# A change to a kernel

A Trainium2 kernel in raw Bass. Each change is traced through the code before it is run; then its result is given, and at the end why.

## The inputs

From the reference program:

~~~python
D_MODEL = 1024
BATCH = 1
SEQ = 2048
DEPTH = 2
DEC_BATCH = 1
DEC_SEQ = 64
PAST_LEN = 2048
F32 = jnp.float32
CHUNK = 64
Q_BLOCK = 128
EPS = 1e-6
N_EVEN = (DEPTH + 1) // 2
N_ODD = DEPTH // 2
H_A = 4
DK_A = 128
DV_A = 128
CONV_W = 4
H_B = 8
Q_LORA = 384
KV_LORA = 256
D_NOPE = 64
D_ROPE = 32
DV_B = 64
ROPE_THETA = 10000.0
H_C = 8
DK_C = 128
DV_C = 128
W_A = H_A * DV_A
W_B = H_B * DV_B
W_C = H_C * DV_C
QKV_A = H_A * (2 * DK_A + DV_A)
IN_E_SPLITS = (QKV_A, H_A, H_A, W_A, Q_LORA, KV_LORA + D_ROPE, W_B)
IN_E = QKV_A + 2 * H_A + W_A + Q_LORA + KV_LORA + D_ROPE + W_B
IN_O = 2 * H_C * DK_C + 2 * W_C
kernel_name = 'hybrid_streaming_gdn_mla_hgrn2_step'
_drawn_inputs = setup_inputs
def setup_inputs(seed: int = 0) -> dict:
    key = jax.random.key(seed)
    ks = jax.random.split(key, 32)
    D = D_MODEL
    def nrm(k, shape, s):
        return jax.random.normal(k, shape, F32) * s
    dt0 = jnp.exp(jax.random.uniform(ks[16], (N_EVEN, H_A), F32, math.log(1e-3), math.log(1e-1)))
    return {
        'x_prompt': nrm(ks[0], (BATCH, SEQ, D), 1.0),
        'x_sample': nrm(ks[1], (DEC_BATCH, DEC_SEQ, D), 1.0),
        'c_prompt': nrm(ks[2], (BATCH, D), 1.0),
        'c_sample': nrm(ks[3], (DEC_BATCH, D), 1.0),
        'cache_ckv': nrm(ks[4], (N_EVEN, DEC_BATCH, PAST_LEN, KV_LORA), 1.0),
        'cache_kr': nrm(ks[5], (N_EVEN, DEC_BATCH, PAST_LEN, D_ROPE), 1.0),
        'state_delta': nrm(ks[6], (N_EVEN, DEC_BATCH, H_A, DK_A, DV_A), 0.1),
        'state_conv': nrm(ks[7], (N_EVEN, DEC_BATCH, CONV_W - 1, QKV_A), 1.0),
        'state_hgrn': nrm(ks[8], (N_ODD, DEC_BATCH, H_C, DK_C, DV_C), 0.1),
        'w_ada': nrm(ks[9], (DEPTH, D, 3 * D), 0.5 * D ** -0.5),
        'b_ada': nrm(ks[10], (DEPTH, 3 * D), 0.01),
        'g_pre': 1.0 + nrm(ks[11], (DEPTH, D), 0.01),
        'g_post': 1.0 + nrm(ks[12], (DEPTH, D), 0.01),
        'w_in_e': nrm(ks[13], (N_EVEN, D, IN_E), D ** -0.5),
        'conv_w': nrm(ks[14], (N_EVEN, CONV_W, QKV_A), CONV_W ** -0.5),
        'a_log': jnp.log(jax.random.uniform(ks[15], (N_EVEN, H_A), F32, 1.0, 16.0)),
        'dt_bias': dt0 + jnp.log(-jnp.expm1(-dt0)),
        'g_norm_a': 1.0 + nrm(ks[17], (N_EVEN, DV_A), 0.01),
        'g_q': 1.0 + nrm(ks[18], (N_EVEN, Q_LORA), 0.01),
        'w_uq': nrm(ks[19], (N_EVEN, Q_LORA, H_B * (D_NOPE + D_ROPE)), Q_LORA ** -0.5),
        'g_kv': 1.0 + nrm(ks[20], (N_EVEN, KV_LORA), 0.01),
        'w_ukv': nrm(ks[21], (N_EVEN, KV_LORA, H_B * (D_NOPE + DV_B)), KV_LORA ** -0.5),
        'w_out_e': nrm(ks[22], (N_EVEN, W_A + W_B, D), (W_A + W_B) ** -0.5),
        'w_in_o': nrm(ks[23], (N_ODD, D, IN_O), D ** -0.5),
        'lb_logits': nrm(ks[24], (DEPTH, H_C * DK_C), 0.1),
        'g_norm_c': 1.0 + nrm(ks[25], (N_ODD, DV_C), 0.01),
        'w_out_o': nrm(ks[26], (N_ODD, W_C, D), W_C ** -0.5),
    }
def setup_inputs(seed=0):
    import zlib
    import numpy as np
    out = dict(_drawn_inputs(seed))
    spreads = {}
    factors = {'cache_ckv': 4.759,
     'cache_kr': 8.0,
     'state_hgrn': 33.696,
     'g_pre': 3.876,
     'g_post': 147.438,
     'g_norm_a': 200.0,
     'g_q': 48.417,
     'g_kv': 32.091,
     'g_norm_c': 200.0,
     'a_log': 2.97}
    for name, (base, spread) in spreads.items():
        noise = np.random.default_rng([zlib.crc32(name.encode()), seed]).standard_normal(out[name].shape)
        drawn = base * np.exp(spread * noise) if base else spread * noise
        out[name] = __import__('jax').numpy.asarray(drawn.astype(out[name].dtype))
    for name, factor in factors.items():
        out[name] = (out[name] * factor).astype(out[name].dtype)
    return out
~~~

## The kernel

This version passes the check below. Parts that the changes do not touch are left out, as marked.

~~~python
from contextlib import ExitStack
import concourse.bass as bass
from concourse import mybir
F32 = mybir.dt.float32
I32 = mybir.dt.int32
ALU = mybir.AluOpType
ACT = mybir.ActivationFunctionType
AX = mybir.AxisListType.X
P = 128
D = 1024
KD = D // P
SEQ = 2048
NT = SEQ // P
TILES = NT + 1
SAMPLE = NT
DEC = 64
CH = 64
PAST = 2048
EPS = 1e-6
# ... lines 20 to 22 left out
HB, NOPE, ROPE, DV = 8, 64, 32, 64
HQ = NOPE + ROPE
# ... lines 25 to 28 left out
LEVELS = (1, 2, 4, 8, 16, 32)
# ... lines 30 to 35 left out
        self.eng, self.sem, self.per, self.k = eng, sem, per, 0
# ... lines 37 to 48 left out
    def sb(name, shape, dt=F32):
        return ctx.enter_context(nc.sbuf_tensor(name, shape, dt))
# ... lines 51 to 53 left out
    def sem(name):
        sems.append(nc.alloc_semaphore(name))
        return sems[-1]
# ... lines 57 to 69 left out
    body(0, 0, 0, first=True)
# ... lines 71 to 77 left out
def last(t):
    return isinstance(t, int) and t == SAMPLE
# ... lines 80 to 83 left out
        sb, ps, sem = stage(nc, ctx)
# ... lines 85 to 87 left out
        rows = sb("rows", [2, 3 * D])
# ... lines 89 to 207 left out
        pool.tensor_tensor(rs[:, 0:1], ms[:, 0:1], keep["mhalf"][:, 0:1], ALU.pow).then_inc(S["x_rs"], 1)
# ... lines 209 to 236 left out
        sb, ps, sem = stage(nc, ctx)
# ... lines 238 to 254 left out
        ms = sb("a_ms", [P, 1])
        rs = sb("a_rs", [P, 1])
# ... lines 257 to 259 left out
        bank = [ps(f"a_p{i}") for i in range(6)]
        S = norm_sems(sem, "a")
        cs_in = [sem("a_cs_in0"), sem("a_cs_in1")]
        stored = [sem("a_stored0"), sem("a_stored1")]
        const_in = sem("a_const_in")
# ... lines 265 to 326 left out
                pool.tensor_tensor(rs2[:, :], ms2[:, :], keep["mhalf"][:, 0:2], ALU.pow).then_inc(lat_rs, 1)
# ... lines 328 to 427 left out
def bc(ap, n):
    return ap.unsqueeze(2).to_broadcast([ap.shape[0], ap.shape[1], n])
def over_heads(ap, h):
    return ap.unsqueeze(1).to_broadcast([ap.shape[0], h, ap.shape[1]])
# ... lines 432 to 434 left out
def delta(nc, io, keep, scr):
    H = HA
    with ExitStack() as ctx:
        sb, ps, sem = stage(nc, ctx)
# ... lines 439 to 448 left out
        qk, sq = sb("d_qk", [P, 2 * H, P]), sb("d_sq", [P, 2 * H, P])
        ss8, r8, qs8 = sb("d_ss8", [P, 8]), sb("d_r8", [P, 8]), sb("d_qs8", [P, 8])
        vb, kb, kd = sb("d_vb", [P, 2, H, P]), sb("d_kb", [P, 2, H, P]), sb("d_kd", [P, 2, H, P])
        qkT, qe = sb("d_qkT", [P, 2 * H, P]), sb("d_qe", [P, 2, H, P])
        M, MT, A = sb("d_M", [P, H, P]), sb("d_MT", [P, H, P]), sb("d_A", [P, 2, H, P])
        CT = sb("d_CT", [P, 2, 5, H, P])
        T, U, X = sb("d_T", [P, 2, H, P]), sb("d_U", [P, 2, H, P]), sb("d_X", [P, H, P])
        wT, u, vn = sb("d_wT", [P, H, P]), sb("d_u", [P, H, P]), sb("d_vn", [P, H, P])
        St = sb("d_S", [P, H, P])
        o, osq, gz = sb("d_o", [P, H, P]), sb("d_osq", [P, H, P]), sb("d_gz", [P, H, P])
        os4, or4 = sb("d_os4", [P, H]), sb("d_or4", [P, H])
        oT = sb("d_oT", [P, 2, H, P])
# ... lines 461 to 463 left out
        R = {n: sem("d_" + n) for n in names}
        CTs, Xs, Xo, YYs, TUs = sem("d_CTs"), sem("d_Xs"), sem("d_Xo"), sem("d_YYs"), sem("d_TUs")
        wSs, vns, kvs, Ss = sem("d_wSs"), sem("d_vns"), sem("d_kvs"), sem("d_Ss")
        in_, stored = [sem("d_in0"), sem("d_in1")], [sem("d_st0"), sem("d_st1")]
        z_in = [sem("d_z0"), sem("d_z1")]
        const_in, state_out, state_in, s0 = sem("d_const"), sem("d_s_out"), sem("d_s_in"), sem("d_s0")
        link, olink, plink, ea, qs_in = sem("d_link"), sem("d_olink"), sem("d_plink"), sem("d_ea"), sem("d_qs_in")
        block = ctx.enter_context(nc.Block())
        flat = lambda b: b.rearrange("p h t -> p (h t)")
        heads = lambda b: b[:, :].rearrange("p (h t) -> p h t", h=H)
        def state(ap):
            return ap.rearrange("h d e -> d h e")
# ... lines 476 to 492 left out
            def load_z(t, p, ahead=0):
                sp.dma_start(za[:, p, :], scr["z"][ahead:][t, :, 0:H * P]).then_inc(z_in[p], 16)
# ... lines 495 to 535 left out
                    ln.link(pool.tensor_tensor(r8[:, :], ss8[:, :], keep["mhalf"][:, :], ALU.pow))
# ... lines 537 to 543 left out
                    pool.tensor_tensor(or4[:, :], os4[:, :], keep["mhalf"][:, 0:H], ALU.pow).then_inc(R["or4"], 1)
# ... lines 545 to 553 left out
                    pool.tensor_tensor(T[:, p, :, :], over_heads(keep["ident"][:, :], H), T[:, p, :, :], ALU.subtract).then_inc(R["T1"], 1)
                    pool.wait_ge(R["MT_out"], a + 1)
                    ln.link(pool.tensor_tensor(U[:, p, :, :], MT[:, :, :], over_heads(keep["levels"][:, 0, :], H), ALU.mult))
                    pool.tensor_tensor(U[:, p, :, :], over_heads(keep["ident"][:, :], H), U[:, p, :, :], ALU.subtract).then_inc(R["U1"], 1)
# ... lines 558 to 645 left out
                def chunk(c):
                    lo, hi = c * CH, (c + 1) * CH
                    if c:
                        pe.wait_ge(Ss, t * 2 + 1)
                    elif not last(t):
                        pe.wait_ge(Ss, t * 2)
                    for h in range(H):
                        mm = pe.matmul(BS[lo:hi, h * P:(h + 1) * P], wT[:, h, lo:hi], St[:, h, :], start=True, stop=True)
                    mm.then_inc(wSs, 1)
                    for h in range(H):
                        pe.matmul(BO[lo:hi, h * P:(h + 1) * P], qe[:, p, h, lo:hi], St[:, h, :],
                                  start=h == 0, stop=False, skip_group_check=True)
                def into_state(c):
                    lo, hi = c * CH, (c + 1) * CH
                    pe.wait_ge(vns, t * 2 + c + 1)
                    if not (last(t) and c):
                        for h in range(H):
                            mm = pe.matmul(BS[:, h * P:(h + 1) * P], kd[lo:hi, p, h, :], vn[lo:hi, h, :], start=True, stop=True)
                        mm.then_inc(kvs, 1)
# ... lines 665 to 772 left out
                def update(c):
                    if not (last(t) and c):
                        dve.wait_ge(kvs, t * 2 + c + 1)
                        for h in range(H):
                            d = dve.scalar_tensor_tensor(out=St[:, h, :], in0=St[:, h, :], scalar=eS[:, p, h, c:c + 1],
                                                         in1=BS[:, h * P:(h + 1) * P], op0=ALU.mult, op1=ALU.add)
                        d.then_inc(Ss, 1)
# ... lines 780 to 842 left out
                    dve.tensor_scalar(os4[:, :], os4[:, :], 1.0 / P, EPS, ALU.mult, ALU.add).then_inc(R["os"], 1)
# ... lines 844 to 850 left out
                    dve.tensor_tensor(qe[:, p, :, :], qkT[:, 0:H, :], EB[:, :, :], ALU.mult).then_inc(R["qe"], 1)
# ... lines 852 to 854 left out
                    dve.tensor_tensor(A[:, p, :, :], heads(A0), Em[:, :, :], ALU.mult).then_inc(R["A"], 1)
# ... lines 856 to 859 left out
                    dve.tensor_tensor(o[:, :, :], o[:, :, :], bc(or4[:, :], P), ALU.mult).then_inc(R["normed"], 1)
                    dve.wait_ge(R["normed"], t + 1)
                    dve.tensor_tensor(o[:, :, :], o[:, :, :], gz[:, :, :], ALU.mult).then_inc(R["og"], 1)
# ... lines 863 to 867 left out
def keys(nc, io, keep, scr, kT, V, sample):
    G = 4
    tag = "ks" if sample else "kp"
    with ExitStack() as ctx:
        sb, ps, sem = stage(nc, ctx)
# ... lines 873 to 958 left out
        def _(act):
            f, n = drain(act, act.copy, 0, k_a), 0
            for g in range(N):
                tiles, rows = parts(g)
# ... lines 963 to 970 left out
        def _(dve):
# ... lines 972 to 974 left out
            for g in range(N):
                tiles, rows = parts(g)
# ... lines 977 to 981 left out
def attention(nc, io, keep, scr, kT, V, sample):
    tag = "s" if sample else "q"
    tiles = [SAMPLE] if sample else list(range(NT))
    with ExitStack() as ctx:
        sb, ps, sem0 = stage(nc, ctx)
        sem = lambda n: sem0(f"{tag}_{n}")
# ... lines 988 to 1006 left out
        q_in, z_in, stored = ([sem(n + "0"), sem(n + "1")] for n in ("q_in", "z_in", "st"))
# ... lines 1008 to 1011 left out
        scale = float(HQ) ** -0.5
        flat = sps[:, :, :].rearrange("p a b -> p (a b)")
# ... lines 1014 to 1036 left out
        after = lambda z: sizes[z.m + 1] if z.m + 1 < len(sizes) else None
# ... lines 1038 to 1046 left out
        def _(sp):
# ... lines 1048 to 1052 left out
            def load_z(m):
                sp.dma_start(zb[:, m % 2, :], scr["z"][tiles[m], :, 512:1024]).then_inc(z_in[m % 2], 16)
# ... lines 1055 to 1091 left out
        def _(pe):
            pe.wait_ge(w_in, 3 * 16)
            ident = keep["ident"]
# ... lines 1095 to 1117 left out
            def scores(z, h, p):
                pe.wait_ge(qc_r, h + (z.q0 + 1))
                for b in range(z.nb):
                    lo, hi = z.bank(b)
# ... lines 1122 to 1128 left out
            def step(z):
                more = after(z)
# ... lines 1131 to 1142 left out
                def product(h, b):
# ... lines 1144 to 1147 left out
                    for j in range(4 * b, min(4 * b + 4, z.kt)):
                        rows = min(P, z.n - j * P)
# ... lines 1150 to 1183 left out
        def _(act):
# ... lines 1185 to 1201 left out
            def exps(z, h, p):
                act.wait_ge(mx_r, h + (z.q0 + 1))
                for b in range(z.nb):
                    lo, hi = z.bank(b)
# ... lines 1206 to 1211 left out
            def step(z):
                more = after(z)
# ... lines 1214 to 1241 left out
        def _(dve):
# ... lines 1243 to 1253 left out
            def maxima(z, h, p):
                for b in range(z.nb):
                    lo, hi = z.bank(b)
# ... lines 1257 to 1265 left out
            def step(z):
                m, more = z.m, after(z)
                gate = zb[:, m % 2, :].rearrange("p (h e) -> p h e", h=HB)
# ... lines 1269 to 1294 left out
def gate_rows(nc, keep, layer, sb, sem, banks, gB, tag):
    dg = sb(f"{tag}_dg", [P, 2 * KD, P])
    diag, rows, got = sem(f"{tag}_diag"), sem(f"{tag}_rows"), sem(f"{tag}_got")
# ... lines 1298 to 1300 left out
            u = dve.tensor_scalar(dg[:, n, :], keep["ident"][:, :], keep["gg"][:, layer, c, k:k + 1], None, ALU.mult)
# ... lines 1302 to 1317 left out
def close_even(nc, io, keep, scr, w_ahead, ahead_in):
    with ExitStack() as ctx:
        sb, ps, sem = stage(nc, ctx)
# ... lines 1321 to 1326 left out
        ms, rs = sb("c_ms", [P, 1]), sb("c_rs", [P, 1])
        bank = [ps(f"c_b{i}") for i in range(4)]
        w_in, mm_r, y_r, ms_r, rs_r, yn, out = (sem("c_" + n) for n in ("w_in", "mm", "y", "ms", "rs", "yn", "out"))
        in_, stored = [sem("c_in0"), sem("c_in1")], [sem("c_st0"), sem("c_st1")]
# ... lines 1331 to 1357 left out
                pool.tensor_tensor(rs[:, :], ms[:, :], keep["mhalf"][:, 0:1], ALU.pow).then_inc(rs_r, 1)
# ... lines 1359 to 1398 left out
def in_odd(nc, io, keep, scr, w_ahead, ahead_in):
    with ExitStack() as ctx:
        sb, ps, sem = stage(nc, ctx)
# ... lines 1402 to 1410 left out
        ms, rs = sb("e_ms", [P, 1]), sb("e_rs", [P, 1])
        xps = [ps("e_x0"), ps("e_x1")]
        bank = [ps(f"e_p{i}") for i in range(4)]
# ... lines 1414 to 1419 left out
        flat = lambda b: b.rearrange("p h t -> p (h t)")
        part = lambda j, m: r[:, j, m * 512:(m + 1) * 512]
        @block.sync
        def _(sp):
# ... lines 1424 to 1428 left out
            def step(t, p, i):
# ... lines 1430 to 1433 left out
                sp.dma_start(scr["qkg"][t, :, 0:D], r[:, 0, :]).then_inc(st[0], 16)
                sp.wait_ge(k_r, t + 1)
                sp.dma_start(scr["qkg"][t, :, D:2 * D], r[:, 1, :]).then_inc(st[1], 16)
                sp.wait_ge(v_out, t * 2 + 2)
                sp.dma_start(scr["iz"][t, :, 0:D], r[:, 3, :]).then_inc(st[3], 16)
                sp.wait_ge(G_r, t + 1)
                sp.dma_start(scr["qkg"][t, :, 2 * D:3 * D], r[:, 2, :]).then_inc(st[2], 16)
                sp.wait_ge(a_out, t * 6 + 6)
                sp.dma_start(scr["iz"][t, :, D:2 * D], r[:, 4, :]).then_inc(st[4], 16)
            tiles_of(sp, step)
            for j in range(5):
                sp.wait_ge(st[j], TILES * 16)
# ... lines 1446 to 1453 left out
        def _(act):
# ... lines 1455 to 1457 left out
            def step(t, p, i):
# ... lines 1459 to 1462 left out
                drain(t, 2, flat(sg[:, 0:4, :]), ACT.Sigmoid)
                drain(t, 3, flat(sg[:, 4:8, :]), ACT.Sigmoid)
# ... lines 1465 to 1467 left out
                act.activation(flat(fg[:, :, :]), flat(fg[:, :, :]), ACT.Ln).then_inc(lf_r, 1)
# ... lines 1469 to 1500 left out
        def _(dve):
            def step(t, p, i):
# ... lines 1503 to 1506 left out
                for h in range(HC):
                    u = dve.tensor_scalar(fg[:, h, :], sg[:, h, :], keep["lb"][:, 1, h:h + 1], keep["lb"][:, 0, h:h + 1], ALU.mult, ALU.add)
# ... lines 1509 to 1511 left out
                dve.tensor_scalar(r[:, 1, :], flat(fg[:, :, :]), -1.0, 1.0, ALU.mult, ALU.add).then_inc(k_r, 1)
                if not last(t):
# ... lines 1514 to 1517 left out
                    dve.tensor_copy(part(3, n - 4), bank[n % 4][:, :]).then_inc(v_out, 1)
                dve.wait_ge(lf_r, t + 1)
                dve.wait_ge(st[2], t * 16)
                dve.tensor_tensor_scan(r[:, 2, :], flat(reset[:, :, :]), flat(fg[:, :, :]), 0.0, ALU.mult, ALU.add).then_inc(G_r, 1)
            dve.memset(reset[:, :, :], 1.0).then_inc(init, 1)
            dve.wait_ge(init, 1)
            dve.memset(reset[:, :, :].rearrange("p h (c t) -> p (h c) t", t=CH)[:, :, 0:1], 0.0).then_inc(init, 1)
            dve.wait_ge(init, 2)
            dve_norm(dve, 0, 0, 0)
            dve_hT(dve, 0, 0)
# ... lines 1528 to 1541 stand in the diff
        kdT, kd, qe = sb("h_kdT", [P, H, P]), sb("h_kd", [P, 2, H, P]), sb("h_qe", [P, 2, H, P])
        St = sb("h_S", [P, H, P])
        o, osq = sb("h_o", [P, H, P]), sb("h_osq", [P, H, P])
# ... lines 1545 to 1557 stand in the diff
        block = ctx.enter_context(nc.Block())
# ... lines 1559 to 1573 stand in the diff
                    sp.dma_start(io["y_sample"][0], y[0:DEC, :]).then_inc(stored, 16)
# ... lines 1575 to 1605 stand in the diff
            store_y(SAMPLE)
            sp.wait_ge(state_out, 32)
# ... lines 1608 to 1683 stand in the diff
            pe.wait_ge(const_in, 32)
            pe.wait_ge(init, 1)
# ... lines 1686 to 1790 stand in the diff
            dve.memset(KLv[:, :, :, :], 0.0)
            dve.memset(St[:, :, :], 0.0).then_inc(init, 1)
            dve.wait_ge(init, 1)
            def tail(u, p, i):
                dve.wait_ge(q_in[p], (i + 1) * 16)
                dve.wait_ge(R["kdt"], u)
                Gc = rq[:, p, 2, :, :].rearrange("p h (c t) -> p (h c) t", t=CH)
                dve.tensor_tensor(kdT[:, :, :].rearrange("p h (c t) -> p (h c) t", t=CH), Gc[:, :, CH - 1:CH].to_broadcast([P, 2 * H, CH]), Gc,
                                  ALU.subtract).then_inc(R["tail"], 1)
            def differences(u, p, n):
# ... lines 1801 to 1864 stand in the diff
                                         op0=ALU.mult, op1=ALU.mult).then_inc(R["yn"], 1)
                dve.wait_ge(R["yn"], t + 1)
                dve.tensor_tensor(y[:, :], y[:, :], xt[:, :], ALU.add).then_inc(R["out"], 1)
# ... lines 1868 to 1903 stand in the diff
        ("qkv", (TILES, P, NCT, P)), ("z", (TILES, P, D)), ("ba", (TILES, P, 8)), ("cq", (TILES, P, QL)),
        ("oa", (TILES, P, 512)), ("ob", (TILES, P, 512)), ("x1", (TILES, P, D)), ("qkg", (TILES, P, 3 * D)), ("iz", (TILES, P, 2 * D)))}
    with ExitStack() as ctx:
        keep = {n: ctx.enter_context(nc.sbuf_tensor("k_" + n, list(s), F32)) for n, s in (
            ("ident", (P, P)), ("cums", (P, P)), ("strict", (P, P)), ("blk", (P, P)), ("low1", (P, P)),
            ("levels", (P, 6, P)), ("ones", (P, P)), ("mhalf", (P, 8)), ("lb", (P, 2, KD)),
            ("mA", (P, 2, 2, KD)), ("mB", (P, 2, 2, KD)), ("gg", (P, 2, 2, KD)))}
        even = ExitStack()
        sb, _, sem = stage(nc, even)
        w_even, even_in = sb("w_even", [P, KD, IN_E]), sem("even_in")
        modulation(nc, io, keep, w_even, even_in)
        in_even(nc, io, keep, scr, w_even, even_in)
        even.close()
        delta(nc, io, keep, scr)
        with ExitStack() as kv:
            kT = kv.enter_context(nc.sbuf_tensor("kT", [P, HB, PAST + DEC], F32))
            V = kv.enter_context(nc.sbuf_tensor("V", [P, NT + 1, HB, DV + 1], F32))
            for sample in (False, True):
                keys(nc, io, keep, scr, kT, V, sample)
# ... lines 1923 to 1964 left out
    io = {n: nc.dram_tensor(n, a.shape, F32, kind="ExternalInput").ap() for n, a in arrays.items()}
    for n, s in OUTS:
        io[n] = nc.dram_tensor(n, s, F32, kind="ExternalOutput").ap()
# ... lines 1968 to 1970 left out
~~~

## The check

Each version is built for the chip and then run in the instruction-level simulator with its race detector on. The run must end, and the outputs must be finite and agree with the reference within bounds. A version can fail by a data race, a semaphore race, a deadlock, NaN or inf, wrong values, a read of memory that it has not written, or a refusal by the build. The simulator fills memory that was never written with NaN and refuses most reads of bytes that still belong to an earlier tile.

## Change 1, to the kernel above

~~~diff
--- before.py
+++ after.py
@@ -1528,14 +1528,15 @@
             tiles_of(dve, step)
 def hgrn(nc, io, keep, scr):
     H = HC
+    NL = len(LEVELS)
     with ExitStack() as ctx:
         sb, ps, sem = stage(nc, ctx)
         w = sb("h_w", [P, KD, D])
         rq = sb("h_rq", [P, 2, 3, H, P])
-        rz = sb("h_rz", [P, 2, 2, H, P])
+        rv, rz = sb("h_rv", [P, 2, H, P]), sb("h_rz", [P, 2, H, P])
         gB = sb("h_gB", [P, 2, D])
-        gnc = sb("h_gnc", [P, P])
-        EG = sb("h_EG", [P, 2, H, P])
+        gnT = sb("h_gnT", [P, 1])
+        EG, ED = sb("h_EG", [P, H, P]), sb("h_ED", [P, 2, H])
         DL, EL = sb("h_DL", [P, 2, 512]), sb("h_EL", [P, 2, 2, 512])
         KLv, QLv = sb("h_KL", [P, 2, H, P]), sb("h_QL", [P, 2, 512])
         A = sb("h_A", [P, 2, H, P])
@@ -1545,13 +1546,13 @@
         os8, or8 = sb("h_os8", [P, 8]), sb("h_or8", [P, 8])
         oT = sb("h_oT", [P, H, P])
         xt, y = sb("h_xt", [P, D]), sb("h_y", [P, D])
-        ms, rs, hold = sb("h_ms", [P, 1]), sb("h_rs", [P, 1]), sb("h_hold", [P, 6])
+        ms, rs, hold = sb("h_ms", [P, 2]), sb("h_rs", [P, 2]), sb("h_hold", [P, NL])
         bank = [ps(f"h_b{i}") for i in range(8)]
-        names = "EG fin tail kd kdt kd_out dq dg qe o_ps o_out gate on sum os or normed og ogt oT_out mm y ms rs yn out".split()
+        names = "EG fin tail kd kdt kd_out dq dg qe kd2 l64 t64 o_ps sq os or og ogt oT_out mm y ms rs yn out".split()
         R = {n: sem("h_" + n) for n in names}
         dls, els, kqs, scs, Ac = (sem("h_" + n) for n in ("dl", "el", "kq", "sc", "Ac"))
         Ss, kSs, qSs = sem("h_Ss"), sem("h_kSs"), sem("h_qSs")
-        q_in, z_in = [sem("h_q_in0"), sem("h_q_in1")], [sem("h_z_in0"), sem("h_z_in1")]
+        q_in, v_in, z_in = ([sem(f"h_{n}_in0"), sem(f"h_{n}_in1")] for n in "qvz")
         x_in, stored = sem("h_x_in"), sem("h_stored")
         const_in, state_out, state_in, init = sem("h_const"), sem("h_so"), sem("h_si"), sem("h_init")
         dve_rows, pe_rows = gate_rows(nc, keep, 1, sb, sem, bank, gB, "h")
@@ -1559,15 +1560,19 @@
         flat = lambda b: b.rearrange("p h t -> p (h t)")
         heads4 = lambda b: b[:, :].rearrange("p (h t) -> p h t", h=4)
         state = lambda ap: ap.rearrange("h d e -> d h e")
+        level_bank = lambda p, n: bank[(n + p) % 2]
+        misc = lambda h: bank[2 + h // 4][:, h % 4 * P:(h % 4 + 1) * P]
+        out_of = lambda h: bank[6 + h // 4][:, h % 4 * P:(h % 4 + 1) * P]
         def halves(ap, b):
             return ap.rearrange("p h (n a b) -> p (h n) a b", a=2, b=b)
         @block.sync
         def _(sp):
-            sp.dma_start(gnc[:, :], io["g_norm_c"][0:1, :].to_broadcast([P, P])).then_inc(const_in, 16)
+            sp.dma_start(gnT[:, :], io["g_norm_c"][0:1, :].rearrange("a p -> p a"), allow_slow_non_contiguous=True).then_inc(const_in, 16)
             def load_q(t, p, ahead=0):
                 sp.dma_start(rq[:, p, :, :, :], scr["qkg"][ahead:][t].rearrange("p (j h t) -> p j h t", j=3, h=H)).then_inc(q_in[p], 16)
-            def load_z(t, p, ahead=0):
-                sp.dma_start(rz[:, p, :, :, :], scr["iz"][ahead:][t].rearrange("p (j h t) -> p j h t", j=2, h=H)).then_inc(z_in[p], 16)
+            def load_v(t, p, ahead=0):
+                sp.dma_start(rv[:, p, :, :], scr["iz"][ahead:][t, :, 0:D].rearrange("p (h t) -> p h t", h=H)).then_inc(v_in[p], 16)
+                sp.dma_start(rz[:, p, :, :], scr["iz"][ahead:][t, :, D:2 * D].rearrange("p (h t) -> p h t", h=H)).then_inc(z_in[p], 16)
             def store_y(t):
                 sp.wait_ge(R["out"], t + 1)
                 if last(t):
@@ -1575,31 +1580,30 @@
                 else:
                     sp.dma_start(io["y_prompt"][0].rearrange("(t p) d -> t p d", p=P)[t], y[:, :]).then_inc(stored, 16)
             load_q(0, 0)
-            load_z(0, 0)
+            load_v(0, 0)
             load_q(1, 1)
             sp.dma_start(w[:, :, :], io["w_out_o"][0].rearrange("(k p) n -> p k n", p=P)).then_inc(const_in, 16)
             def step(t, p, i, first=False):
+                if not last(t):
+                    sp.wait_ge(R["og"], t)
+                    sp.wait_ge(kSs, t)
+                    load_v(t, 1 - p, ahead=1)
                 if not (isinstance(t, int) and t + 2 > SAMPLE):
                     sp.wait_ge(R["qe"], t + 1)
-                    sp.wait_ge(Ac, t * 6 + 6)
+                    sp.wait_ge(Ac, t * NL + NL)
                     load_q(t, p, ahead=2)
-                if not last(t):
-                    sp.wait_ge(R["og"], t)
-                    sp.wait_ge(R["o_ps"], t)
-                    load_z(t, 1 - p, ahead=1)
-                if isinstance(t, int) and t == NT - 1:
-                    sp.wait_ge(Ss, 2 * NT)
-                    sp.dma_start(state(io["p_hgrn"][0, 0]), St[:, :, :]).then_inc(state_out, 16)
-                    sp.wait_ge(state_out, 16)
-                    sp.wait_ge(R["o_ps"], NT)
-                    sp.dma_start(St[:, :, :], state(io["state_hgrn"][0, 0])).then_inc(state_in, 16)
-                if last(t):
-                    sp.wait_ge(Ss, 2 * NT + 1)
-                    sp.dma_start(state(io["s_hgrn"][0, 0]), St[:, :, :]).then_inc(state_out, 16)
                 if not (isinstance(t, int) and t < 2):
                     store_y(t - 2)
                 if not first:
                     sp.dma_start(xt[:, :], scr["x1"][t - 1]).then_inc(x_in, 16)
+                if isinstance(t, int) and t == NT - 1:
+                    sp.wait_ge(Ss, NT)
+                    sp.dma_start(state(io["p_hgrn"][0, 0]), St[:, :, :]).then_inc(state_out, 16)
+                    sp.wait_ge(state_out, 16)
+                    sp.dma_start(St[:, :, :], state(io["state_hgrn"][0, 0])).then_inc(state_in, 16)
+                if last(t):
+                    sp.wait_ge(Ss, NT + 1)
+                    sp.dma_start(state(io["s_hgrn"][0, 0]), St[:, :, :]).then_inc(state_out, 16)
             after_first(sp, step)
             store_y(SAMPLE - 1)
             sp.dma_start(xt[:, :], scr["x1"][SAMPLE]).then_inc(x_in, 16)
@@ -1608,76 +1612,96 @@
             sp.wait_ge(stored, TILES * 16)
         @block.gpsimd
         def _(pool):
-            def inner(u, p, i):
+            def grown(u, p):
                 pool.wait_ge(R["EG"], u + 1)
-                pool.tensor_tensor(qe[:, p, :, :], rq[:, p, 0, :, :], EG[:, p, :, :], ALU.mult).then_inc(R["qe"], 1)
+                pool.tensor_tensor(qe[:, p, :, :], rq[:, p, 0, :, :], EG[:, :, :], ALU.mult).then_inc(R["qe"], 1)
             def close(t):
                 pool.wait_ge(R["ms"], t + 1)
-                pool.tensor_tensor(rs[:, :], ms[:, :], keep["mhalf"][:, 0:1], ALU.pow).then_inc(R["rs"], 1)
+                pool.tensor_tensor(rs[:, 0:1], ms[:, 0:1], keep["mhalf"][:, 0:1], ALU.pow).then_inc(R["rs"], 1)
             def step(t, p, i, first=False):
-                pool.wait_ge(z_in[p], (i + 1) * 16)
-                pool.tensor_tensor(rz[:, p, 1, :, :], rz[:, p, 1, :, :], over_heads(gnc[:, :], H), ALU.mult).then_inc(R["gate"], 1)
                 if not last(t):
                     pool.wait_ge(R["o_ps"], t)
-                    inner(t + 1, 1 - p, i + p)
-                if not (isinstance(t, int) and t < 2):
-                    close(t - 2)
+                    grown(t + 1, 1 - p)
                 pool.wait_ge(R["os"], t + 1)
                 pool.tensor_tensor(or8[:, :], os8[:, :], keep["mhalf"][:, :], ALU.pow).then_inc(R["or"], 1)
-            pool.wait_ge(const_in, 32)
-            inner(0, 0, 0)
+                if not first:
+                    close(t - 1)
+            grown(0, 0)
             after_first(pool, step)
-            close(SAMPLE - 1)
             close(SAMPLE)
         @block.scalar
         def _(act):
-            def decays(u, p, i):
+            def decays(u, p):
                 act.wait_ge(R["tail"], u + 1)
                 act.activation(flat(kdT[:, :, :]), flat(kdT[:, :, :]), ACT.Exp).then_inc(R["fin"], 1)
-                act.activation(flat(EG[:, p, :, :]), flat(rq[:, p, 2, :, :]), ACT.Exp).then_inc(R["EG"], 1)
+                act.wait_ge(R["kd2"], u)
+                act.activation(flat(EG[:, :, :]), flat(rq[:, p, 2, :, :]), ACT.Exp).then_inc(R["EG"], 1)
             def level(u, n):
-                act.wait_ge(dls, u * 6 + n + 1)
-                act.activation(EL[:, n % 2, :, :], DL[:, :, :], ACT.Exp).then_inc(els, 1)
+                act.wait_ge(dls, u * NL + n + 1)
+                if n:
+                    act.activation(EL[:, n % 2, :, :], DL[:, :, :], ACT.Exp).then_inc(els, 1)
+                else:
+                    act.activation(EL[:, 0, 1, :], DL[:, 1, :], ACT.Exp).then_inc(els, 1)
+            def between_halves(u, p):
+                act.wait_ge(R["l64"], u + 1)
+                act.wait_ge(R["dg"], u + 1)
+                act.copy(A[0:CH, p, :, CH:P], level_bank(p, 0)[0:CH, :].rearrange("p (h t) -> p h t", h=H)).then_inc(R["t64"], 1)
             def kd_rows(u, p):
                 act.wait_ge(R["kdt"], u + 1)
-                act.copy(flat(kd[:, p, 0:4, :]), bank[4][:, :])
-                act.copy(flat(kd[:, p, 4:8, :]), bank[5][:, :]).then_inc(R["kd_out"], 1)
-            def close(t):
-                act.wait_ge(R["mm"], t + 1)
-                act.wait_ge(stored, t * 16)
-                act.copy(y[:, 0:512], bank[4][:, :])
-                act.copy(y[:, 512:D], bank[5][:, :]).then_inc(R["y"], 1)
+                act.copy(flat(kd[:, p, 0:4, :]), bank[2][:, :])
+                act.copy(flat(kd[:, p, 4:8, :]), bank[3][:, :]).then_inc(R["kd_out"], 1)
+            def squares(t):
+                act.wait_ge(R["o_ps"], t + 1)
+                act.wait_ge(R["or"], t)
+                if not (isinstance(t, int) and t < 2):
+                    act.wait_ge(R["y"], 2 * t - 2)
+                for h in range(H):
+                    a = act.activation(osq[:, h, :], out_of(h), ACT.Square, scale=float(P) ** -0.5, accum_out=os8[:, h:h + 1])
+                a.then_inc(R["sq"], 1)
+            def close(t, j):
+                act.wait_ge(R["mm"], 2 * t + j + 1)
+                if not j:
+                    act.wait_ge(stored, t * 16)
+                    act.wait_ge(R["rs"], t)
+                act.wait_ge(R["sq"], TILES if last(t) else t + 2)
+                act.copy(y[:, j * 512:(j + 1) * 512], bank[4][:, :])
+                act.activation(flat(osq[:, 4 * j:4 * j + 4, :]), bank[4][:, :], ACT.Square, scale=float(D) ** -0.5, accum_out=ms[:, j:j + 1]).then_inc(R["y"], 1)
             def step(t, p, i, first=False):
                 more = not last(t)
                 if more:
-                    act.wait_ge(Ss, t * 2)
-                    decays(t + 1, 1 - p, i + p)
+                    decays(t + 1, 1 - p)
+                    level(t + 1, 0)
+                squares(t)
                 if more:
-                    level(t + 1, 0)
-                    kd_rows(t + 1, 1 - p)
+                    between_halves(t + 1, 1 - p)
                     level(t + 1, 1)
                     level(t + 1, 2)
-                act.wait_ge(R["o_ps"], t + 1)
-                act.copy(flat(o[:, 0:4, :]), bank[6][:, :])
-                act.copy(flat(o[:, 4:8, :]), bank[7][:, :]).then_inc(R["o_out"], 1)
+                    kd_rows(t + 1, 1 - p)
+                if not first:
+                    close(t - 1, 0)
                 if more:
                     level(t + 1, 3)
                     level(t + 1, 4)
+                act.wait_ge(R["ogt"], t + 1)
+                act.wait_ge(R["mm"], 2 * t)
+                act.activation(flat(oT[:, 0:4, :]), bank[2][:, :], ACT.Copy, scale=gnT[:, 0:1])
+                act.activation(flat(oT[:, 4:8, :]), bank[3][:, :], ACT.Copy, scale=gnT[:, 0:1]).then_inc(R["oT_out"], 1)
                 if more:
                     level(t + 1, 5)
-                act.wait_ge(R["ogt"], t + 1)
-                act.wait_ge(R["mm"], t)
-                act.copy(flat(oT[:, 0:4, :]), bank[2][:, :])
-                act.copy(flat(oT[:, 4:8, :]), bank[3][:, :]).then_inc(R["oT_out"], 1)
                 if not first:
-                    close(t - 1)
-            decays(0, 0, 0)
+                    close(t - 1, 1)
+            act.wait_ge(const_in, 32)
+            decays(0, 0)
             level(0, 0)
+            between_halves(0, 0)
+            level(0, 1)
+            level(0, 2)
             kd_rows(0, 0)
-            for n in range(1, 6):
+            for n in range(3, NL):
                 level(0, n)
             after_first(act, step)
-            close(SAMPLE)
+            close(SAMPLE, 0)
+            close(SAMPLE, 1)
         @block.tensor
         def _(pe):
             pe_rows(pe)
@@ -1686,105 +1710,120 @@
             ident = keep["ident"]
             def diagonal(u, p, i):
                 pe.wait_ge(q_in[p], (i + 1) * 16)
-                pe.wait_ge(R["kd_out"], u)
-                if not (isinstance(u, int) and u < 3):
-                    pe.wait_ge(R["y"], u - 2)
+                pe.wait_ge(R["oT_out"], u - 1) if not (isinstance(u, int) and u < 2) else None
                 for h in range(H):
-                    mm = pe.matmul(bank[4 + h // 4][:, h % 4 * P:(h % 4 + 1) * P], rq[:, p, 1, h, :], rq[:, p, 0, h, :], start=True, stop=True)
+                    mm = pe.matmul(misc(h), rq[:, p, 1, h, :], rq[:, p, 0, h, :], start=True, stop=True)
                 mm.then_inc(R["dq"], 1)
             def kd_transposes(u):
+                pe.wait_ge(R["kd2"], u + 1)
+                for h in range(H):
+                    mm = pe.transpose(misc(h), kdT[:, h, :], ident[:, :])
+                mm.then_inc(R["kdt"], 1)
+            def between_halves(u, p):
                 pe.wait_ge(R["kd"], u + 1)
-                pe.wait_ge(R["dg"], u + 1)
+                pe.wait_ge(R["qe"], u + 1)
+                if not (isinstance(u, int) and u == 0):
+                    pe.wait_ge(Ac, u * NL - 1)
                 for h in range(H):
-                    mm = pe.transpose(bank[4 + h // 4][:, h % 4 * P:(h % 4 + 1) * P], kdT[:, h, :], ident[:, :])
-                mm.then_inc(R["kdt"], 1)
-            def level(u, n):
-                pe.wait_ge(kqs, u * 6 + n + 1)
+                    mm = pe.matmul(level_bank(p, 0)[0:CH, h * CH:(h + 1) * CH], kdT[:, h, 0:CH], qe[:, p, h, CH:P], start=True, stop=True)
+                mm.then_inc(R["l64"], 1)
+            def level(u, p, n):
+                pe.wait_ge(kqs, u * NL + n + 1)
                 if n >= 2:
-                    pe.wait_ge(Ac, u * 6 + n - 1)
+                    pe.wait_ge(Ac, u * NL + n - 1)
+                elif n == 1:
+                    pe.wait_ge(R["t64"], u + 1)
                 else:
-                    pe.wait_ge(Ac, u * 6)
+                    pe.wait_ge(Ac, u * NL)
                 for h in range(H):
-                    mm = pe.matmul(bank[n % 2][:, h * CH:(h + 1) * CH], KLv[:, n % 2, h, :], QLv[:, n % 2, h * CH:(h + 1) * CH],
+                    k = KLv[:, n % 2, h, :] if n else rq[:, p, 1, h, :]
+                    mm = pe.matmul(level_bank(p, n + 1)[:, h * CH:(h + 1) * CH], k, QLv[:, n % 2, h * CH:(h + 1) * CH],
                                    start=True, stop=True)
                 mm.then_inc(scs, 1)
-            def chunk(t, p, c):
-                lo, hi = c * CH, (c + 1) * CH
-                if c:
-                    pe.wait_ge(Ss, t * 2 + 1)
-                elif not last(t):
-                    pe.wait_ge(Ss, t * 2)
+            def output(t, p, i):
+                pe.wait_ge(v_in[p], (i + 1) * 16)
+                pe.wait_ge(R["og"], t)
+                pe.wait_ge(R["kd2"], t + 1)
+                if last(t):
+                    pe.wait_ge(state_in, 16)
                 else:
-                    pe.wait_ge(state_in, 16)
+                    pe.wait_ge(Ss, t)
                 for h in range(H):
-                    mm = pe.matmul(bank[6 + h // 4][lo:hi, h % 4 * P:(h % 4 + 1) * P], qe[:, p, h, lo:hi], St[:, h, :],
-                                   start=h % 4 == 0, stop=False, skip_group_check=True)
+                    mm = pe.matmul(out_of(h), qe[:, p, h, :], St[:, h, :], start=h % 4 == 0, stop=False, skip_group_check=True)
                 mm.then_inc(qSs, 1)
-                if not (last(t) and c):
-                    for h in range(H):
-                        mm = pe.matmul(bank[2 + h // 4][:, h % 4 * P:(h % 4 + 1) * P], kd[lo:hi, p, h, :], rz[lo:hi, p, 0, h, :],
-                                       start=True, stop=True)
-                    mm.then_inc(kSs, 1)
-            PIECES = ((0, 0, KD // 2), (0, KD // 2, KD), (1, 0, KD // 2), (1, KD // 2, KD - 2), (1, KD - 2, KD))
-            def project(t, n):
-                j, k0, k1 = PIECES[n]
-                if n == 0:
+                pe.wait_ge(R["t64"], t + 1)
+                pe.wait_ge(Ac, t * NL + NL)
+                for h in range(H):
+                    mm = pe.matmul(out_of(h), A[:, p, h, :], rv[:, p, h, :], start=False, stop=h % 4 == 3, skip_group_check=True)
+                mm.then_inc(R["o_ps"], 1)
+            def into_state(t, p):
+                rows = CH if last(t) else P
+                pe.wait_ge(R["kd_out"], t + 1)
+                if last(t):
+                    pe.wait_ge(R["oT_out"], t)
+                else:
+                    pe.wait_ge(R["dg"], t + 2)
+                for h in range(H):
+                    mm = pe.matmul(misc(h), kd[0:rows, p, h, :], rv[0:rows, p, h, :], start=True, stop=True)
+                mm.then_inc(kSs, 1)
+            def project(t, j, k0, k1):
+                if k0 == 0:
                     pe.wait_ge(R["oT_out"], t + 1)
-                    if isinstance(t, int) and t + 1 >= SAMPLE:
-                        pe.wait_ge(R["y"], t)
-                    else:
-                        pe.wait_ge(R["kd_out"], t + 3)
+                    pe.wait_ge(R["y"], 2 * t + j)
                 for k in range(k0, k1):
-                    mm = pe.matmul(bank[4 + j][:, :], oT[:, k, :], w[:, k, j * 512:(j + 1) * 512], start=k == 0, stop=k == KD - 1)
-                if k1 == KD and j:
+                    mm = pe.matmul(bank[4][:, :], oT[:, k, :], w[:, k, j * 512:(j + 1) * 512], start=k == 0, stop=k == KD - 1)
+                if k1 == KD:
                     mm.then_inc(R["mm"], 1)
             def step(t, p, i, first=False):
-                more = not last(t)
+                more, u, pu = not last(t), t + 1, 1 - p
                 if more:
-                    diagonal(t + 1, 1 - p, i + p)
-                pe.wait_ge(z_in[p], (i + 1) * 16)
-                pe.wait_ge(R["oT_out"], t)
-                pe.wait_ge(R["o_out"], t)
-                pe.wait_ge(R["kd_out"], t + 1)
-                pe.wait_ge(R["qe"], t + 1)
-                chunk(t, p, 0)
+                    diagonal(u, pu, i + p)
+                output(t, p, i)
                 if more:
-                    kd_transposes(t + 1)
-                    level(t + 1, 0)
+                    between_halves(u, pu)
                 if not first:
-                    project(t - 1, 0)
-                chunk(t, p, 1)
-                pe.wait_ge(Ac, t * 6 + 6)
+                    project(t - 1, 0, 0, 4)
+                into_state(t, p)
+                if more:
+                    level(u, pu, 0)
+                    level(u, pu, 1)
+                if not first:
+                    project(t - 1, 0, 4, 8)
+                if more:
+                    pe.wait_ge(Ss, t + 1)
+                    kd_transposes(u)
+                    level(u, pu, 2)
+                    level(u, pu, 3)
+                if not first:
+                    project(t - 1, 1, 0, 3)
+                if more:
+                    level(u, pu, 4)
+                pe.wait_ge(R["og"], t + 1)
+                if more:
+                    pe.wait_ge(R["kd_out"], t + 2)
+                else:
+                    pe.wait_ge(Ss, t + 1)
                 for h in range(H):
-                    mm = pe.matmul(bank[6 + h // 4][:, h % 4 * P:(h % 4 + 1) * P], A[:, p, h, :], rz[:, p, 0, h, :],
-                                   start=False, stop=h % 4 == 3, skip_group_check=True)
-                mm.then_inc(R["o_ps"], 1)
-                for n in range(1, 4):
-                    if more:
-                        level(t + 1, n)
-                    if not first:
-                        project(t - 1, n)
+                    mm = pe.transpose(misc(h), o[:, h, :], ident[:, :])
+                mm.then_inc(R["ogt"], 1)
+                if not first:
+                    project(t - 1, 1, 3, 6)
                 if more:
-                    pe.wait_ge(Ss, t * 2 + 2)
-                else:
-                    pe.wait_ge(Ss, t * 2 + 1)
-                pe.wait_ge(R["og"], t + 1)
-                for h in range(H):
-                    mm = pe.transpose(bank[2 + h // 4][:, h % 4 * P:(h % 4 + 1) * P], o[:, h, :], ident[:, :])
-                mm.then_inc(R["ogt"], 1)
-                if more:
-                    level(t + 1, 4)
+                    level(u, pu, 5)
                 if not first:
-                    project(t - 1, 4)
-                if more:
-                    level(t + 1, 5)
+                    project(t - 1, 1, 6, 8)
             diagonal(0, 0, 0)
+            between_halves(0, 0)
+            level(0, 0, 0)
+            level(0, 0, 1)
+            pe.wait_ge(R["dg"], 1)
             kd_transposes(0)
-            for n in range(6):
-                level(0, n)
+            for n in range(2, NL):
+                level(0, 0, n)
+            pe.wait_ge(R["kd_out"], 1)
             after_first(pe, step)
-            for n in range(len(PIECES)):
-                project(SAMPLE, n)
+            project(SAMPLE, 0, 0, 8)
+            project(SAMPLE, 1, 0, 8)
         @block.vector
         def _(dve):
             dve_rows(dve)
@@ -1801,64 +1840,77 @@
                 b = LEVELS[n]
                 g = halves(rq[:, p, 2, :, :], b)
                 mid = g[:, :, 0, b - 1:b].to_broadcast([P, 512 // b, b])
-                dve.tensor_tensor(DL[:, 0, :].rearrange("p (n b) -> p n b", b=b), mid, g[:, :, 0, :], ALU.subtract)
+                if n:
+                    dve.tensor_tensor(DL[:, 0, :].rearrange("p (n b) -> p n b", b=b), mid, g[:, :, 0, :], ALU.subtract)
                 dve.tensor_tensor(DL[:, 1, :].rearrange("p (n b) -> p n b", b=b), g[:, :, 1, :], mid, ALU.subtract).then_inc(dls, 1)
             def diagonal(u, p):
                 dve.wait_ge(R["dq"], u + 1)
                 for j in range(2):
-                    v = dve.tensor_tensor(A[:, p, 4 * j:4 * j + 4, :], heads4(bank[4 + j]), over_heads(keep["ident"][:, :], 4), ALU.mult)
+                    v = dve.tensor_tensor(A[:, p, 4 * j:4 * j + 4, :], heads4(bank[2 + j]), over_heads(keep["ident"][:, :], 4), ALU.mult)
                 v.then_inc(R["dg"], 1)
+            def tail_keys(u, p):
                 dve.wait_ge(R["fin"], u + 1)
                 dve.tensor_tensor(kdT[:, :, :], rq[:, p, 1, :, :], kdT[:, :, :], ALU.mult).then_inc(R["kd"], 1)
+            def over_tile(u, p):
+                dve.wait_ge(R["l64"], u + 1)
+                dve.wait_ge(R["kd"], u + 1)
+                first, whole = EG[:, :, CH - 1:CH], EG[:, :, P - 1:P]
+                if last(u):
+                    dve.tensor_copy(ED[:, p, :].unsqueeze(2), first)
+                else:
+                    dve.tensor_tensor(ED[:, p, :].unsqueeze(2), first, whole, ALU.mult)
+                    dve.tensor_tensor(kdT[:, :, 0:CH], kdT[:, :, 0:CH], whole.to_broadcast([P, H, CH]), ALU.mult)
+                dve.tensor_tensor(qe[:, p, :, CH:P], qe[:, p, :, CH:P], first.to_broadcast([P, H, CH]), ALU.mult).then_inc(R["kd2"], 1)
             def operands(u, p, n):
                 b = LEVELS[n]
-                dve.wait_ge(els, u * 6 + n + 1)
+                dve.wait_ge(els, u * NL + n + 1)
                 if n >= 2:
-                    dve.wait_ge(scs, u * 6 + n - 1)
-                dve.tensor_tensor(halves(KLv[:, n % 2, :, :], b)[:, :, 0, :], halves(rq[:, p, 1, :, :], b)[:, :, 0, :],
-                                  EL[:, n % 2, 0, :].rearrange("p (n b) -> p n b", b=b), ALU.mult)
+                    dve.wait_ge(scs, u * NL + n - 1)
+                if n:
+                    dve.tensor_tensor(halves(KLv[:, n % 2, :, :], b)[:, :, 0, :], halves(rq[:, p, 1, :, :], b)[:, :, 0, :],
+                                      EL[:, n % 2, 0, :].rearrange("p (n b) -> p n b", b=b), ALU.mult)
                 dve.tensor_tensor(QLv[:, n % 2, :].rearrange("p (n b) -> p n b", b=b), halves(rq[:, p, 0, :, :], b)[:, :, 1, :],
                                   EL[:, n % 2, 1, :].rearrange("p (n b) -> p n b", b=b), ALU.mult).then_inc(kqs, 1)
             def take(u, p, n):
                 b = LEVELS[n]
-                dve.wait_ge(scs, u * 6 + n + 1)
+                dve.wait_ge(scs, u * NL + n + 1)
                 if n:
-                    dve.wait_ge(Ac, u * 6 + n)
+                    dve.wait_ge(Ac, u * NL + n)
+                else:
+                    dve.wait_ge(R["t64"], u + 1)
                 dve.memset(hold[:, n:n + 1], 0.0)
                 dst = A[:, p, :, :].rearrange("p h (n a b) -> p h n a b", a=2, b=b)[:, :, :, 1, :]
-                src = bank[n % 2][:, :].rearrange("p (h n b) -> p h n b", h=H, b=b)
+                src = level_bank(p, n + 1)[:, :].rearrange("p (h n b) -> p h n b", h=H, b=b)
                 mask = keep["levels"][:, n, :].bitcast(I32).rearrange("p (n a b) -> p n a b", a=2, b=b)[:, :, 1, :]
                 dve.copy_predicated(dst, mask.unsqueeze(1).to_broadcast([P, H, CH // b, b]), src).then_inc(Ac, 1)
-            def update(t, p, c):
-                if not (last(t) and c):
-                    dve.wait_ge(qSs, t * 2 + c + 1)
-                    dve.wait_ge(kSs, t * 2 + c + 1)
-                    for h in range(H):
-                        v = dve.scalar_tensor_tensor(out=St[:, h, :], in0=St[:, h, :], scalar=EG[:, p, h, (c + 1) * CH - 1:(c + 1) * CH],
-                                                     in1=bank[2 + h // 4][:, h % 4 * P:(h % 4 + 1) * P], op0=ALU.mult, op1=ALU.add)
-                    v.then_inc(Ss, 1)
+            def update(t, p):
+                dve.wait_ge(qSs, t + 1)
+                dve.wait_ge(kSs, t + 1)
+                for h in range(H):
+                    v = dve.scalar_tensor_tensor(out=St[:, h, :], in0=St[:, h, :], scalar=ED[:, p, h:h + 1], in1=misc(h),
+                                                 op0=ALU.mult, op1=ALU.add)
+                v.then_inc(Ss, 1)
             def slot(u, p, n):
                 operands(u, p, n)
-                if n < 5:
+                if n < NL - 1:
                     differences(u, p, n + 1)
                 if n:
                     take(u, p, n - 1)
-            def squares(t):
-                dve.wait_ge(R["o_out"], t + 1)
-                dve.tensor_tensor(osq[:, :, :], o[:, :, :], o[:, :, :], ALU.mult).then_inc(R["on"], 1)
-                dve.wait_ge(R["on"], t + 1)
-                dve.tensor_reduce(os8[:, :], osq[:, :, :], AX, ALU.add).then_inc(R["sum"], 1)
-                dve.wait_ge(R["sum"], t + 1)
-                dve.tensor_scalar(os8[:, :], os8[:, :], 1.0 / P, EPS, ALU.mult, ALU.add).then_inc(R["os"], 1)
-            def gated(t, p):
+            def mean(t):
+                dve.wait_ge(R["sq"], t + 1)
+                dve.tensor_scalar(os8[:, :], os8[:, :], EPS, None, ALU.add).then_inc(R["os"], 1)
+            def gated(t, p, i):
                 dve.wait_ge(R["or"], t + 1)
-                dve.tensor_tensor(o[:, :, :], o[:, :, :], bc(or8[:, :], P), ALU.mult).then_inc(R["normed"], 1)
-                dve.wait_ge(R["normed"], t + 1)
-                dve.wait_ge(R["gate"], t + 1)
-                dve.tensor_tensor(o[:, :, :], o[:, :, :], rz[:, p, 1, :, :], ALU.mult).then_inc(R["og"], 1)
+                dve.wait_ge(z_in[p], (i + 1) * 16)
+                dve.wait_ge(R["ogt"], t)
+                for h in range(H):
+                    v = dve.scalar_tensor_tensor(out=o[:, h, :], in0=out_of(h), scalar=or8[:, h:h + 1], in1=rz[:, p, h, :],
+                                                 op0=ALU.mult, op1=ALU.mult)
+                v.then_inc(R["og"], 1)
+            def mean_y(t):
+                dve.wait_ge(R["y"], 2 * t + 2)
+                dve.scalar_tensor_tensor(out=ms[:, 0:1], in0=ms[:, 0:1], scalar=EPS, in1=ms[:, 1:2], op0=ALU.add, op1=ALU.add).then_inc(R["ms"], 1)
             def close(t):
-                dve.wait_ge(R["y"], t + 1)
-                dve.tensor_tensor_reduce(flat(osq[:, :, :]), y[:, :], y[:, :], 1.0 / D, EPS, ALU.mult, ALU.add, ms[:, :]).then_inc(R["ms"], 1)
                 dve.wait_ge(R["rs"], t + 1)
                 dve.wait_ge(x_in, (t + 1) * 16)
                 dve.scalar_tensor_tensor(out=y[:, :], in0=y[:, :], scalar=rs[:, 0:1], in1=gB[:, cond(t), :],
@@ -1868,36 +1920,42 @@
             def step(t, p, i, first=False):
                 u, pu = t + 1, 1 - p
                 more = not last(t)
+                old = not (isinstance(t, int) and t < 2)
                 if more:
                     tail(u, pu, i + p)
                     differences(u, pu, 0)
-                take(t, p, 5)
+                take(t, p, NL - 1)
+                if old:
+                    close(t - 2)
                 if more:
                     dve.wait_ge(R["o_ps"], t)
                     diagonal(u, pu)
+                    tail_keys(u, pu)
                     slot(u, pu, 0)
-                update(t, p, 0)
+                mean(t)
+                update(t, p)
                 if more:
+                    over_tile(u, pu)
                     slot(u, pu, 1)
-                update(t, p, 1)
-                if not (isinstance(t, int) and t < 2):
-                    close(t - 2)
-                if more:
                     slot(u, pu, 2)
-                squares(t)
+                gated(t, p, i)
                 if more:
                     slot(u, pu, 3)
-                gated(t, p)
-                if more:
                     slot(u, pu, 4)
                     slot(u, pu, 5)
+                if not first:
+                    mean_y(t - 1)
             tail(0, 0, 0)
             differences(0, 0, 0)
             diagonal(0, 0)
-            for n in range(6):
+            tail_keys(0, 0)
+            slot(0, 0, 0)
+            over_tile(0, 0)
+            for n in range(1, NL):
                 slot(0, 0, n)
             after_first(dve, step)
             close(SAMPLE - 1)
+            mean_y(SAMPLE)
             close(SAMPLE)
 def program(nc, io):
     scr = {n: nc.dram_tensor("scr_" + n, list(s), F32, kind="Internal").ap() for n, s in (
~~~

### Trace

1. Hunks in order.
- Declarations: `NL` = 6. `rz` [P,2,2,H,P] splits into `rv` and `rz`. `gnc` becomes `gnT` [P,1], `EG` loses a slot, `ED` is added, `ms`/`rs` get two columns.
- Semaphores: `kd2 l64 t64 sq` are added, `gate on sum o_out normed` go, and `v_in` is new.
- Lambdas: `level_bank` (banks 0,1), `misc` (banks 2,3), `out_of` (banks 6,7).
- SP: `load_v` loads two buffers, waits move, and `Ss` counts once per tile.
- Pool: `grown`, `close(t - 1)`, no gate product.
- ACT: `between_halves`, `squares` with accumulators, `close(t, j)` twice per tile, new step order.
- PE: `between_halves`, `output`, `into_state`, `project` on bank 4 only, new step order.
- DVE: `over_tile`, one `update`, `mean`, `gated` from PSUM, `mean_y`, new step order.

2. Space: `EG` drops 4 KiB per partition and `gnc` 512 bytes; `rv` plus `rz` equal the old `rz`. Growth is a few words, so no sum is needed.

3. Is bank 2 free for `diagonal(0, 0, 0)`, which has no `oT_out` wait at u=0? `gate_rows` receives the banks, and its body is partly left out. PE waits `init` ≥ 1 first, and DVE raises `init` only after `dve_rows(dve)`. VectorE is strict FIFO by the Trainium skill's PSUM page, so the DVE reads of those banks precede it.

4. Banks 2,3 in tile t, u=t+1. `diagonal(u)` waits `oT_out` ≥ t. `into_state(t)` waits `dg` ≥ t+2. `kd_transposes(u)` follows `pe.wait_ge(Ss, t + 1)`. The o transposes wait `kd_out` ≥ t+2. Each writer waits for the preceding reader; for the last tile `oT_out` ≥ 16 and `Ss` ≥ 17 do the same.

5. Banks 0,1. For u=1, p=1: `between_halves` writes bank (0+1)%2 = 1, level 0 bank 0, level 1 bank 1. Bank 1 last held tile 0's level 4, (5+0)%2 = 1, taken at `Ac` = 5, and the wait is `Ac` ≥ 1*6-1 = 5. Level 0 takes bank 0 after tile 0's level 5, with `Ac` ≥ 6. Level 1 waits `t64` ≥ 2. These agree.

6. Does `over_tile` read its own fresh writes? It scales `kdT` after waiting `kd`, and scales `qe` after `l64`, which PE raises after its own `qe` wait. `ED` is consumed in `update` of the following step, after `qSs`; PE reached that through `kd2`. The second chunk's decay is `EG[...,127]`, the first's `EG[...,63]`, so the two-chunk algebra also holds: the state gets both factors, and first-half keys get the second. Level 0 may use raw keys, because its key factor is exp(0).

7. `EG` has one slot. `decays(u)` waits `kd2` ≥ u before overwriting it. Tile t's pool read precedes `between_halves`, hence `l64`, hence `kd2`. No overlap arises.

8. Squares: ACT overwrites `os8` after `or` ≥ t, and `osq` after `y` ≥ 2t-2. `gated` reads one PSUM tensor, one SBUF tensor and a [P,1] scalar, so its operands are legal.

9. Now progress, since several engines were reordered. Counts of `mm`: `project` increments only when `k1 == KD`, that is 8, once for j=0 and once for j=1. After `project(t - 1, 1, 6, 8)` it stands at 2t. `y` is raised once per `close(t, j)`.

10. Trip t=0 (first): no `project` or `close` runs. ACT waits `ogt` ≥ 1 and `mm` ≥ 0, copies `oT`, then runs `level(1, 5)`. PE issues the transposes, then `level(1, 1, 5)`. DVE `slot(1, 1, 5)` waits `els` ≥ 12, which ACT reaches. The trip ends with `mm` = 0.

11. Trip t=1, u=2, early part. PE passes `output`, `project(0, 0, 0, 4)`, `into_state`, levels 0 and 1, and `project(0, 0, 4, 8)`, giving `mm` = 1. ACT `close(0, 0)` waits `mm` ≥ 1, `stored` ≥ 0, `rs` ≥ 0 and `sq` ≥ 2, then raises `y` to 1. `project(0, 1, 0, 3)` waits `y` ≥ 0+1. ACT runs levels 3 and 4, PE follows, and DVE gates before slot 3. PE issues the transposes and raises `ogt` to 2.

12. Trip t=1, late part. Can ACT pass its `oT` waits? Its order is `act.wait_ge(R["ogt"], t + 1)`, then `act.wait_ge(R["mm"], 2 * t)`, that is `mm` ≥ 2, then the two `oT` copies, and only afterwards `level(t + 1, 5)`. With `mm` at 1, ACT needs the second half of `project(0, 1, ...)` to end.

13. PE after the transposes runs `project(t - 1, 1, 3, 6)`, which increments nothing as k1=6. Then comes `level(u, pu, 5)`, and only then `project(t - 1, 1, 6, 8)`. `level(2, 0, 5)` begins with `pe.wait_ge(kqs, u * NL + n + 1)`, that is `kqs` ≥ 12+5+1 = 18. Matmuls start in program order, so the 6:8 pieces stay behind this wait.

14. Who raises `kqs` to 18? Only `operands(2, 0, 5)`, one increment per level, the 18th being tile 2's n=5. It first does `dve.wait_ge(els, u * NL + n + 1)`, `els` ≥ 18. `els` is raised once per ACT `level`; after tile 2's level 4 it is 17, and the 18th is `level(2, 5)`, behind ACT's `mm` wait.

15. The cycle is therefore ACT (`mm` ≥ 2) on PE, PE (`kqs` ≥ 18) on DVE, DVE (`els` ≥ 18) on ACT. Could another increment break it? `mm` is raised only in `project`, `els` only in ACT `level`, `kqs` only in `operands`. The removed ACT order had `level(t + 1, 5)` ahead of the `mm` wait; the new one puts it behind. No schedule avoids this.

16. Remaining places, briefly. SP state swap at t=15 waits `Ss` ≥ 16, and the last tile waits `state_in`. `load_v` waits `og` and `kSs` for the slot's previous tile. `store_y(t - 2)` waits `out` ≥ t-1, raised by DVE `close(t - 2)` in the same step. Nothing there fails earlier. The bodies of `after_first` and `stage` are left out, but every t ≥ 1 that is not last has the same cycle.

17. Weighing: buffer and bank hand-overs close, and the operands examined are legal. The three-engine cycle in the second tile of `hgrn` is certain and is met before any output of this stage is complete. The forecast is a hang.

Verdict before the run: it deadlocks (chance of passing: 3 in 100).

### Result

The version deadlocked.

~~~text
DeadlockException: Deadlock detected!
simulate(): machine quiescent with 9 timeline(s) still parked — deadlock:
  Core 0: PE waits for DVE, DVE waits for ACT, ACT waits for PE.
  The program has branches, so an instruction said to be still to come may never run.
  Core 0: PE is stuck at I-19337 (EventSemaphore, just before kernel.py:1740): h_kq (Sem127) is 17 and must be >= 18. DVE I-20384 (TensorTensor, kernel.py:1872) would add 1, but comes 2 instructions after I-20382, where DVE is stuck; 24 more instructions would add to it.
  Core 0: DVE is stuck at I-20382 (EventSemaphore, just before kernel.py:1870): h_el (Sem126) is 17 and must be >= 18. ACT I-18668 (Activation, kernel.py:1642) would add 1, but comes 2 instructions after I-18665, where ACT is stuck; 24 more instructions would add to it.
  Core 0: ACT is stuck at I-18665 (Activation, kernel.py:1687): h_mm (Sem119) is 1 and must be >= 2. PE I-19347 (Matmult, kernel.py:1774) would add 1, but comes 10 instructions after I-19337, where PE is stuck; 12 more instructions would add to it.
  Core 0: PL is stuck at I-18516 (TensorTensor, kernel.py:1620): h_ms (Sem121) is 0 and must be >= 1. DVE I-20390 (TensorScalarPtr, kernel.py:1912) would add 1, but comes 6 instructions after I-20382, where DVE is stuck; 6 more instructions would add to it.
  Core 0: SP is stuck at I-216
~~~

## Trying a fix

Step 15 found this cycle: PE has h_kq 17 of 18, DVE h_el 17 of 18, ACT h_mm 1 of 2. ACT must run level 5 before its `ogt` and `mm` waits; that level needs only `dls`, from `slot(u, pu, 4)`, so PE's new interleaving stays.

~~~diff
--- before.py
+++ after.py
@@ -1683,10 +1683,9 @@
                     level(t + 1, 3)
                     level(t + 1, 4)
+                    level(t + 1, 5)
                 act.wait_ge(R["ogt"], t + 1)
                 act.wait_ge(R["mm"], 2 * t)
                 act.activation(flat(oT[:, 0:4, :]), bank[2][:, :], ACT.Copy, scale=gnT[:, 0:1])
                 act.activation(flat(oT[:, 4:8, :]), bank[3][:, :], ACT.Copy, scale=gnT[:, 0:1]).then_inc(R["oT_out"], 1)
-                if more:
-                    level(t + 1, 5)
                 if not first:
                     close(t - 1, 1)
~~~

`slot(u, pu, 4)` raises `dls` without needing `ogt` ≥ t+1 or `oT_out`, so ACT raises `els`, DVE raises `kqs`, and PE reaches `project(t - 1, 1, 6, 8)` and `mm` = 2t. `EL[:, 1]` is free, because that `dls` follows `operands(u, pu, 3)`. No count or buffer changes. The remaining risk is a second fault in later tiles or the last one, which the hang hid, or wrong values; the printed hand-overs close there. Chance of passing: 87 in 100.

The patched version passed the check.

The run confirms that hoisting ACT's level 5 cures the fault; the patched version was not run on a chip. The forecast's "without needing `ogt` ≥ t+1 or `oT_out`" is too wide: `diagonal(u)`, whose `dq` DVE awaits earlier, waits `oT_out` ≥ t. Only tile t's `oT` copies are not needed. They now stand behind level 5. The forecast's "must" is too strong as well. By the code, putting ACT's level 5 between its `ogt` and `mm` waits, or running `project(t - 1, 1, 6, 8)` before PE's `level(u, pu, 5)`, would also open the cycle. Neither was run.

## Why change 1 failed

Before change 1, ACT issued `level(t + 1, 5)` ahead of its `mm` wait, and PE placed `project(t - 1, 4)` ahead of `level(t + 1, 5)`. Both protections went.

The deciding rule comes from the code and the message: each of the three in-order queues holds, behind its own unmet wait, the increment that another of them waits for. A chip would hang too. The Trainium skill's page "Debugging Trainium Hangs" names unsatisfiable semaphore waits as a cause.

The trace in hindsight. Steps 12 to 15 decided it and hold. Step 3 rests partly on the left-out body of `gate_rows`, and step 16 notes that `after_first` and `stage` are unseen. The first result settles that the run gets as far as the second tile of `hgrn`. The later state swap and last-tile waits were not reached there; the patched version, which changes only the place of ACT's level 5, ran through them and passed.

To carry over. When work is reordered on several engines, write out each engine's queue trip by trip until all the waits count; here the second tile already shows the cycle. Check that no awaited increment sits behind a wait that needs, directly or through other engines, work that the waiting engine issues only after its own wait.
